# A change to a kernel

A Trainium2 kernel in raw Bass. Each change is traced through the code before it is run; then its result is given, and at the end why.

## The inputs

From the reference program:

~~~python
D_MODEL = 1024
BATCH = 1
SEQ = 256
DEPTH = 2
NORM_EPS = 1e-6
GLA_HEADS = 4
GLA_DV = D_MODEL // 8
GLA_DK = GLA_DV // 2
GLA_LOWRANK = 16
GLA_TAU = 16.0
GLA_CHUNK = 64
NSA_HEADS = 8
NSA_KV_GROUPS = 2
NSA_HEAD_DIM = D_MODEL // 16
CMP_BLOCK = 32
CMP_STRIDE = 16
CMP_HIDDEN = 4 * NSA_HEAD_DIM
SEL_BLOCK = 64
N_SELECT = 8
WINDOW = 512
Q_BLOCK = 128
D_INNER = 2 * D_MODEL
SSM_HEAD_DIM = 64
SSM_HEADS = D_INNER // SSM_HEAD_DIM
SSM_GROUPS = 4
SSM_STATE = 128
CONV_K = 4
SSM_CHUNK = 64
CONV_CH = D_INNER + 2 * SSM_GROUPS * SSM_STATE
FFN_DENSE = ((8 * D_MODEL // 3 + 127) // 128) * 128
N_EXPERTS = 8
TOP_K = 2
FFN_EXPERT = 7 * D_MODEL // 2
N_EVEN = (DEPTH + 1) // 2
N_ODD = DEPTH // 2
HYB_SPLITS = (GLA_HEADS * GLA_DK, GLA_HEADS * GLA_DK, GLA_HEADS * GLA_DV, GLA_LOWRANK, GLA_HEADS * GLA_DV,
              NSA_HEADS * NSA_HEAD_DIM, 6 * NSA_KV_GROUPS * NSA_HEAD_DIM, 3 * NSA_HEADS)
HYB_IN = sum(HYB_SPLITS)
SSM_SPLITS = (D_INNER, CONV_CH, SSM_HEADS)
def setup_inputs(seed=0):
    out = dict(first_inputs(seed))
    for name, value in second_inputs(seed + 1).items():
        if name != "x":
            out[name + "_2"] = value
    return out
def setup_inputs(seed=0):
    import zlib
    import numpy as np
    out = dict(_drawn_inputs(seed))
    spreads = {}
    factors = {'gla_gk_bias': 5.297,
     'nsa_cmp_pe': 4.675,
     'ssm_conv_b': 4.262,
     'ssm_d': 2.986,
     'pre_norm_gain_2': 2.835,
     'post_norm_gain_2': 3.711,
     'b_ada_2': 2.973}
    for name, (base, spread) in spreads.items():
        noise = np.random.default_rng([zlib.crc32(name.encode()), seed]).standard_normal(out[name].shape)
        drawn = base * np.exp(spread * noise) if base else spread * noise
        out[name] = __import__('jax').numpy.asarray(drawn.astype(out[name].dtype))
    for name, factor in factors.items():
        out[name] = (out[name] * factor).astype(out[name].dtype)
    return out
~~~

## The kernel

This version passes the check below. Parts that the changes do not touch are left out, as marked.

~~~python
import math
import numpy as np
import concourse.bass as bass
from concourse import mybir
from contextlib import ExitStack
F32 = mybir.dt.float32
I32 = mybir.dt.int32
ALU = mybir.AluOpType
ACT = mybir.ActivationFunctionType
AX = mybir.AxisListType
D = 1024
T = 256
NT = 2
KD = 8
EPS = 1e-6
NEG = -1e30
SLOT = 4096
RING = 4
DENSE_TILES = 22
EXPERT_TILES = 28
N_EXP = 8
CAP = 96
HYB_ITEMS = (512, 512, 512, 512, 512, 296)
SSM_BLOCKS = 10
INV_2PI = 1.0 / (2.0 * math.pi)
MAGIC = 12582912.0
PI_PARTS = (6.28125, 1.93500518798828125e-3, 3.01991598e-7, 1.1e-14)
def const_layout():
    widths = [
        ("ident", 128), ("triu", 128), ("glam", 128), ("scanm", 256), ("dist", 512),
        ("cmpb", 240), ("cmpm", 240), ("dil", 512), ("caus", 512), ("iota", 8), ("freq", 8),
        ("ones", 128), ("striu", 128), ("iotac", CAP),
    ]
    at, out = 0, {}
    for name, width in widths:
        out[name] = (at, width)
        at += width
    return out, at
def param_layout():
    widths = [("c", 8), ("c2", 8)]
    widths += [(f"b{i}", 24) for i in range(6)] + [(f"n{i}", 8) for i in range(6)]
    widths += [("post0", 8), ("post1", 8), ("fnorm", 8), ("glan", 1), ("gkb", 2), ("convw", 96), ("convb", 24), ("gnorm", 16), ("pe", 32)]
    at, out = 0, {}
    for name, width in widths:
        out[name] = (at, width)
        at += width
    return out, at
def units(tiles):
    return [(f, min(4, tiles - f)) for f in range(0, tiles, 4)]
class Program:
    NAMES = ("tensor", "vector", "scalar", "gpsimd", "sync")
    def __init__(self, nc, ctx, sems):
        self.nc, self.ctx, self.sems = nc, ctx, sems
        self.marks = {}
        self.queue = {n: [] for n in self.NAMES}
        self.sem = {n: self.semaphore(f"s_{n}") for n in self.NAMES[:4]}
        self.count = {n: 0 for n in self.NAMES[:4]}
    def semaphore(self, name):
        if name not in self.sems:
            self.sems[name] = self.ctx.enter_context(self.nc.semaphore(name))
        return self.sems[name]
    def enter_branch(self, flag):
        self.fence()
        self.outer = (self.queue, self.sem, self.count, flag)
        self.queue = {n: [] for n in self.NAMES}
        self.sem = {n: self.semaphore(f"b_{n}") for n in self.NAMES[:4]}
        self.count = {n: 0 for n in self.NAMES[:4]}
    def leave_branch(self):
        self.fence()
        inner = self.queue
        self.queue, self.sem, self.count, flag = self.outer
        for n in self.NAMES:
            self.queue[n].append(([], (flag, inner[n]), "branch"))
    def put(self, name, build, waits, signal=True):
        if signal:
            self.count[name] += 1
        self.queue[name].append((flat(waits), build, (self.sem[name], 1) if signal else None))
        return (self.sem[name], self.count[name])
    def pe(self, build, *waits, signal=True):
        return self.put("tensor", build, waits, signal)
    def dve(self, build, *waits):
        return self.put("vector", build, waits)
    def act(self, build, *waits):
        return self.put("scalar", build, waits)
    def pool(self, build, *waits):
        return self.put("gpsimd", build, waits)
    def dma(self, name, channel, out, in_, *waits):
        channel[1] += 16
        self.queue[name].append((flat(waits), lambda e: e.dma_start(out, in_), (channel[0], 16)))
        return (channel[0], channel[1])
    def channel(self, name):
        return [self.semaphore(name), 0]
    def fence(self):
        marks = [(self.sem[n], self.count[n]) for n in self.NAMES[:4]]
        for n in self.NAMES[:4]:
            self.queue[n].append((flat(marks), None, None))
        return marks
    def emit(self):
        with self.nc.Block() as block:
            for name in self.NAMES:
                self.emit_engine(block, name)
    def emit_engine(self, block, name):
        def walk(eng, steps):
            seen = {}
            for waits, build, update in steps:
                for s, v in waits:
                    if v > seen.get(s.name, 0):
                        eng.wait_ge(s, v)
                        seen[s.name] = v
                if update == "branch":
                    flag, inner = build
                    value = eng.value_load(flag, min_val=0, max_val=2 * T)
                    with eng.If(value > 0):
                        walk(eng, inner)
                elif build is not None:
                    ins = build(eng)
                    if update is not None:
                        ins.then_inc(*update)
        {"tensor": block.tensor, "vector": block.vector, "scalar": block.scalar,
         "gpsimd": block.gpsimd, "sync": block.sync}[name](lambda eng: walk(eng, self.queue[name]))
def flat(waits):
    out = []
    for w in waits:
        if w is None:
            continue
        if isinstance(w, list):
            out += flat(w)
        else:
            out.append(w)
    return out
class Slots:
    def __init__(self, bufs):
        self.bufs, self.last, self.at = bufs, [[] for _ in bufs], 0
    def take(self):
        i = self.at % len(self.bufs)
        self.at += 1
        return i, self.bufs[i], self.last[i]
    def give(self, i, *tokens):
        self.last[i] = list(tokens)
class Ring:
    def __init__(self, P, slots, order):
        self.P, self.slots, self.order = P, slots, order
        self.asked, self.ready = [], {}
        if order is not None:
            self.chan = [P.channel(f"s_w{i}") for i in range(len(slots))]
            for n in range(len(slots)):
                self.load(n, None)
    def load(self, n, after):
        if self.order is None or n >= len(self.order):
            return
        i = n % len(self.slots)
        src, width = self.order[n]
        self.ready[n] = self.P.dma("sync", self.chan[i], self.slots[i][:, 0:width], src, after)
    def next(self, src, width=SLOT):
        n = len(self.asked)
        self.asked.append((src, width))
        return n, self.slots[n % len(self.slots)], self.ready.get(n)
    def done(self, n, *tokens):
        self.load(n + len(self.slots), list(tokens))
class Reload:
    def __init__(self, P, slots, tag):
        self.P, self.slots, self.n = P, slots, 0
        self.chan = [P.channel(f"s_r{i}") for i in range(len(slots))]
        base = tag
        for i, c in enumerate(self.chan):
            c[1] = P.marks.get((base, i), 0)
        self.free = [None for _ in slots]
        self.tag = tag
    def next(self, src, width=SLOT):
        i = self.n % len(self.slots)
        self.n += 1
        ready = self.P.dma("sync", self.chan[i], self.slots[i][:, 0:width], src, self.free[i])
        self.P.marks[self.tag + 1, i] = self.chan[i][1]
        return i, self.slots[i], ready
    def done(self, i, *tokens):
        self.free[i] = list(tokens)
def pipeline(n, stages, lag):
    for i in range(n + lag * (len(stages) - 1)):
        for s, stage in enumerate(stages):
            if 0 <= i - lag * s < n:
                stage(i - lag * s)
def model(nc, d, out):
    with ExitStack() as ctx:
        build_model(nc, d, out, ctx)
def build_model(nc, d, out, ctx):
    CL, CW = const_layout()
    PL, PW = param_layout()
    def sb(name, shape, dt=F32):
        return ctx.enter_context(nc.sbuf_tensor(name, shape, dt))
    cst = sb("cst", [128, CW])
    par = sb("par", [128, PW])
    small = sb("small", [128, 672])
    X = sb("X", [128, NT, D])
    hT = sb("hT", [128, KD, T])
    macc = sb("macc", [128, 3 * D])
    mods = sb("mods", [128, 6, 24])
    gate_bc = sb("gate_bc", [128, D])
    aT = sb("aT", [128, 2, 4, T])
    sil = sb("sil", [128, 2, T])
    st = sb("st", [128, 64])
    postok = sb("postok", [128, 2], I32)
    ring_mem = [sb(f"ring{i}", [128, SLOT]) for i in range(RING)]
    ARENA = 19500
    arena = sb("arena", [128, ARENA])
    banks = [ctx.enter_context(nc.psum_tensor(f"ps{i}", [128, 512], F32)) for i in range(8)]
    d_dtw = sb("dtw", [128, 8, 32])
    cs = sb("cs", [128, 4, 16])
    flag = sb("flag", [128, 1], I32)
    sems = {}
    def schedule(order):
        P = Program(nc, ctx, sems)
        def C(name):
            a, w = CL[name]
            return cst[:, a:a + w]
        def V(name):
            a, w = PL[name]
            return par[:, a:a + w]
        ident, triu, ones = C("ident"), C("triu"), C("ones")
        class Arena:
            def __init__(self):
                self.at = 0
            def reset(self):
                self.at = 0
            def get(self, *shape):
                n = int(np.prod(shape))
                assert self.at + n <= ARENA, (self.at, n)
                ap = arena[:, self.at:self.at + n]
                self.at += n
                if len(shape) == 2:
                    ap = ap.rearrange("p (a b) -> p a b", b=shape[1])
                elif len(shape) == 3:
                    ap = ap.rearrange("p (a b c) -> p a b c", b=shape[1], c=shape[2])
                return ap
        AR = Arena()
        first = P.channel("s_first")
        for dst, src in ((cst[:, :], d["cst"]), (par[:, :], d["par"]), (small[:, :], d["small"]),
                         (X[:, :, :], d["x"].rearrange("(t p) n -> p t n", p=128)),
                         (postok[:, :], d["pos"]), (d_dtw[:, :, :], d["dtw"])):
            tok = P.dma("sync", first, dst, src)
        loaded = tok
        ring = Ring(P, ring_mem, order)
        P.queue["tensor"].append((flat([loaded]), None, None))
        P.queue["vector"].append((flat([loaded]), None, None))
        P.queue["scalar"].append((flat([loaded]), None, None))
        P.queue["gpsimd"].append((flat([loaded]), None, None))
        cmp2 = small[:, 0:256].rearrange("p (j h n) -> p j h n", j=2, h=2)
        gkup = small[0:16, 256:512]
        rows32 = small[:, 512:608].rearrange("p (a n) -> p a n", a=3)
        PB = Slots(banks)
        class Hold:
            def __init__(self, n):
                self.n = n
                self.bufs = PB.bufs[-n:]
                self.last = PB.last[-n:]
                PB.bufs, PB.last = PB.bufs[:-n], PB.last[:-n]
            def back(self):
                PB.bufs = PB.bufs + self.bufs
                PB.last = PB.last + self.last
        def copy_on(which, out_, in_, *waits):
            if which == 0:
                return P.dve(lambda e: e.tensor_copy(out_, in_), *waits)
            return P.act(lambda e: e.activation(out_, in_, ACT.Copy), *waits)
        def tt(out_, a, b, op, *waits):
            return P.dve(lambda e: e.tensor_tensor(out_, a, b, op), *waits)
        def stt(out_, a, s, b, op0, op1, *waits):
            return P.dve(lambda e: e.scalar_tensor_tensor(out=out_, in0=a, scalar=s, in1=b, op0=op0, op1=op1), *waits)
        def ts(out_, a, s1, s2, op0, op1, *waits):
            if op1 is None:
                return P.dve(lambda e: e.tensor_scalar(out_, a, s1, None, op0), *waits)
            return P.dve(lambda e: e.tensor_scalar(out_, a, s1, s2, op0, op1), *waits)
        def recip(out_, a, *waits):
            return P.dve(lambda e: e.reciprocal(out_, a), *waits)
        def actf(out_, in_, f, *waits, bias=0.0, scale=1.0, accum=None):
            if accum is None:
                return P.act(lambda e: e.activation(out_, in_, f, bias=bias, scale=scale), *waits)
            return P.act(lambda e: e.activation(out_, in_, f, bias=bias, scale=scale, accum_out=accum), *waits)
        def mm(out_, a, b, start, stop, *waits, signal=False):
            return P.pe(lambda e: e.matmul(out_, a, b, start=start, stop=stop, skip_group_check=True),
                        *waits, signal=signal)
        def tr(out_, in_, n, *waits):
            return P.pe(lambda e: e.transpose(out_, in_, ident[0:n, 0:n]), *waits)
        def rsqrt(y, v, t0, *waits):
            a = actf(t0, v, ACT.Ln, *waits)
            a = actf(y, t0, ACT.Exp, a, scale=-0.5)
            b = tt(t0, y, v, ALU.mult, a)
            b = tt(t0, t0, y, ALU.mult, b)
            b = ts(t0, t0, -0.5, 1.5, ALU.mult, ALU.add, b)
            return tt(y, y, t0, ALU.mult, b)
        ex = st[:, 0:16]
        sc = st[:, 16:32]
        cc = par[:, 0:16]
        t = actf(ex, cc, ACT.Exp, scale=-1.0)
        t = ts(ex, ex, 1.0, None, ALU.add, None, t)
        t = recip(ex, ex, t)
        t_sc = tt(sc, cc, ex, ALU.mult, t)
        macc_free = [t_sc]
        mod_tok = {}
        def adaln_steps(i):
            col = 16 + (8 if i >= 4 else 0)
            prev = [None]
            def step(k):
                n, w, ready = ring.next(d["mod"][i][k * 128:(k + 1) * 128, :], 3 * D)
                s = st[:, col + k:col + k + 1]
                wv = w[:, 0:3 * D]
                if k == 0:
                    tok = ts(macc[:, :], wv, s, None, ALU.mult, None, ready, list(macc_free))
                else:
                    tok = stt(macc[:, :], wv, s, macc[:, :], ALU.mult, ALU.add, ready, prev[0])
                prev[0] = tok
                ring.done(n, tok)
            def last():
                bi, bank, free = PB.take()
                for j in range(24):
                    tok = mm(bank[:, j:j + 1], macc[:, j * 128:(j + 1) * 128], ones[:, 0:1], True, True,
                             prev[0], free, signal=(j == 23))
                macc_free[:] = [tok]
                m = mods[:, i, :]
                t1 = tt(m, bank[:, 0:24], V(f"b{i}"), ALU.add, tok)
                PB.give(bi, t1)
                t2 = stt(m[:, 8:16], m[:, 8:16], 1.0, V(f"n{i}"), ALU.add, ALU.mult, t1)
                if i >= 4:
                    t1 = tt(m[:, 16:24], m[:, 16:24], V(f"post{i - 4}"), ALU.mult, t1)
                mod_tok[i] = [t1, t2]
            return [lambda k=k: step(k) for k in range(KD)] + [last]
        background = [step for i in range(6) for step in adaln_steps(i)]
        left = list(background)
        def bg(n=1):
            for _ in range(n):
                if left:
                    left.pop(0)()
        def need_mod(i):
            while i not in mod_tok:
                bg()
        def row_bc(dst, cols, n, *waits):
            toks = []
            for c in range(0, n, 4):
                m = min(4, n - c)
                bi, bank, free = PB.take()
                for j in range(m):
                    tok = mm(bank[:, j * 128:(j + 1) * 128], cols[:, c + j:c + j + 1].broadcast_to([128, 128]), ident, True, True,
                             free, *waits, signal=(j == m - 1))
                toks.append(copy_on(1, dst[:, c * 128:(c + m) * 128], bank[:, 0:m * 128], tok))
                PB.give(bi, toks[-1])
            return toks
# ... lines 345 to 371 left out
        def start_phase():
            P.fence()
            AR.reset()
        def feat(w, n, c, bank_ap, m, *waits):
            wv = w[:, 0:8 * n].rearrange("p (k n) -> p k n", k=8)
            for k in range(KD):
                tok = mm(bank_ap, wv[:, k, c:c + m], hT[:, k, :], k == 0, k == 7, *waits, signal=(k == 7))
            return tok
        def tokm(w, n, c, m, t, bank_ap, *waits):
            wv = w[:, 0:8 * n].rearrange("p (k n) -> p k n", k=8)
            for k in range(KD):
                tok = mm(bank_ap, hT[:, k, t * 128:(t + 1) * 128], wv[:, k, c:c + m], k == 0, k == 7, *waits, signal=(k == 7))
            return tok
        def silu_(dst, src, tmp, *waits):
            return actf(dst, src, ACT.Silu, *waits)
        def turn(src, dst, n, *waits, scale=None):
            ends = []
            for k in range(0, n, 2):
                bi, bank, free = PB.take()
                for j in range(2):
                    for t in range(NT):
                        p = tr(bank[:, j * 256 + t * 128:j * 256 + (t + 1) * 128],
                               src[:, t, (k + j) * 128:(k + j + 1) * 128], 128, free, *waits)
                o_, i_ = dst[:, k:k + 2, :], bank[:, :].rearrange("p (a b) -> p a b", a=2)
                if scale is None:
# ... lines 397 to 402 left out
        def out_proj(mT, tiles, src, *waits):
            n_items = tiles // 4
            H = Hold(4)
            for it in range(n_items):
                n, w, ready = ring.next(src[it, :, :])
                wv = w[:, :].rearrange("p (k n) -> p k n", k=4)
                for kk in range(4):
# ... lines 410 to 417 left out
        def add_gated(i, H, tok, tmp):
            gt = row_bc(gate_bc[:, :], mods[:, i, 16:24], 8)
            for t in range(NT):
                for c in range(2):
                    s = slice(c * 512, (c + 1) * 512)
                    a = tt(tmp[:, 2 * t + c, :], H.bufs[2 * t + c][:, :], gate_bc[:, s], ALU.mult, tok, gt)
                    tt(X[:, t, s], X[:, t, s], tmp[:, 2 * t + c, :], ALU.add, a)
                    H.last[2 * t + c] = [a]
            H.back()
        def attend(branches, pairs, finish):
# ... lines 428 to 433 left out
            H = Hold(2)
# ... lines 435 to 490 left out
        def hybrid():
# ... lines 492 to 507 left out
            def hyb_next(m):
                at = off[0]
                off[0] += 8 * m
                bg()
                return ring.next(d["hyb_w_in"][:, at:at + 8 * m], 8 * m)
# ... lines 513 to 567 left out
            S = AR.get(2, 128)
# ... lines 569 to 673 left out
            for j in range(2):
                src = kc2 if j == 0 else vc2
                n, w, ready = ring.next(d["cmp_w1"][j, :, :])
                wv = w[:, :].rearrange("p (m n) -> p m n", m=16)
                bi, bank, free = PB.take()
                for hh in range(2):
                    for m in range(16):
                        rhs = src[:, :, 2 * m:2 * m + 16 * 14 + 1:16]
                        mm(bank[:, hh * 32:hh * 32 + 30], wv[:, m, hh * 128:(hh + 1) * 128], rhs, m == 0, m == 15, ready, free)
                    for m in range(16):
# ... lines 684 to 755 left out
            def hp_(h):
                return slice(64 * (h // 4), 64 * (h // 4) + 64)
# ... lines 758 to 764 left out
            def finish(b, t, bank, sums, toks):
                r = recip(sums, sums, toks)
                r = tt(sums, sums, gb[:, t, 1 + b:24:3], ALU.mult, r)
                a = tt(tmpo[t], bank[:, :].rearrange("p (h n) -> p h n", h=8), sums.unsqueeze(2).broadcast_to([128, 8, 64]),
                       ALU.mult, r, otok[t])
                otok[t] = tt(ob[t], ob[t], tmpo[t], ALU.add, a, ob_tok[t])
                ob_tok[t] = otok[t]
                return [a]
# ... lines 773 to 782 left out
        def ffn(gu, down_, tiles, after_h, load=None):
            load = load or ring
            us = units(tiles)
            H = Hold(4)
            aslots = Slots([aT[:, i, :, :] for i in range(2)])
            sslots = Slots([sil[:, i, :] for i in range(2)])
            state = {}
            def up(u):
                f, nt = us[u]
                ai, ab, afree = aslots.take()
                ends = []
                for it in range(nt // 2):
                    n, w, ready = load.next(gu[f // 2 + it, :, :])
                    for q in range(2):
                        bi, bank, free = PB.take()
                        feat(w, 512, q * 128, bank[:, 0:256], 128, ready, free, after_h)
                        p = feat(w, 512, 256 + q * 128, bank[:, 256:512], 128)
                        si, sl, sfree = sslots.take()
                        a = actf(sl, bank[:, 0:256], ACT.Silu, p, sfree)
                        m = tt(ab[:, 2 * it + q, :], sl, bank[:, 256:512], ALU.mult, a, afree)
                        sslots.give(si, m)
                        PB.give(bi, m)
                        ends.append(m)
                    load.done(n, p)
                state[u] = (ai, ab, ends)
            def down(u):
                if load is ring:
                    bg(3)
                f, nt = us[u]
                ai, ab, ends = state.pop(u)
                n, w, ready = load.next(down_[u * 128:(u + 1) * 128, 0:nt * D], nt * D)
                wv = w[:, :].rearrange("p (k n) -> p k n", k=4)
                for kk in range(nt):
                    k = f + kk
                    for t in range(NT):
                        for c in range(2):
                            tok = mm(H.bufs[2 * t + c][:, :], ab[:, kk, t * 128:(t + 1) * 128], wv[:, kk, c * 512:(c + 1) * 512],
                                     k == 0, k == tiles - 1, ready, ends, H.last[2 * t + c],
                                     signal=(kk == nt - 1 and t == 1 and c == 1))
                load.done(n, tok)
                aslots.give(ai, tok)
                return tok
            up(0)
            for u in range(len(us)):
                if u + 1 < len(us):
                    up(u + 1)
                tok = down(u)
            return H, tok
        def dense():
            start_phase()
            h = norm_mod(1)
            H, tok = ffn(d["dense_gu"], d["dense_down"], DENSE_TILES, h)
            add_gated(1, H, tok, AR.get(4, 512))
        def moe():
# ... lines 837 to 863 left out
                b = P.dve(lambda e, l=l: e.max_index(i8, m8, l), a, prev)
                b = P.dve(lambda e: e.tensor_copy(f8, i8), b)
                c = tt(wk[:, 0:1], m8[:, 1:2], m8[:, 0:1], ALU.subtract, a, prev)
                c = actf(wk[:, 1:2], wk[:, 0:1], ACT.Exp, c)
                c = ts(wk[:, 2:3], wk[:, 1:2], 1.0, None, ALU.add, None, c)
                c = recip(wk[:, 3:4], wk[:, 2:3], c)
                c = tt(wk[:, 4:5], wk[:, 1:2], wk[:, 3:4], ALU.mult, c)
                g, sl = gt[:, t, :], sel[:, t, :]
                x1 = ts(oh, C("iota"), f8[:, 1:2], None, ALU.is_equal, None, b, prev)
                x2 = ts(sl, C("iota"), f8[:, 0:1], None, ALU.is_equal, None, b)
                x3 = ts(g, sl, wk[:, 3:4], None, ALU.mult, None, x2, c)
                x3 = stt(g, oh, wk[:, 4:5], g, ALU.mult, ALU.add, x1, x3)
                x2 = tt(sl, sl, oh, ALU.add, x3)
                prev = [x2]
                gates.append(x2)
            bi, bank, free = PB.take()
            mm(bank[:, 0:8], C("striu"), sel[:, 0, :], True, True, gates, free)
            mm(bank[:, 8:16], C("striu"), sel[:, 1, :], True, False)
            p = mm(bank[:, 8:16], ones, sel[:, 0, :], False, True, signal=True)
            pf, sf, of = (v.rearrange("p t n -> p (t n)") for v in (posm, sel, over))
            a = stt(pf, bank[:, 0:16], 1.0, sf, ALU.add, ALU.mult, p)
            PB.give(bi, a)
            pos_tok = ts(pf, pf, -1.0, None, ALU.add, None, a)
            a = ts(of, pf, float(CAP), None, ALU.is_ge, None, pos_tok)
            r = P.dve(lambda e: e.tensor_reduce(wk[:, 5:6], of, AX.X, ALU.add), a, prev)
            a = tt(of, of, gt.rearrange("p t n -> p (t n)"), ALU.mult, r)
            bi, bank, free = PB.take()
            p = mm(bank[:, 0:1], ones, wk[:, 5:6], True, True, r, free, signal=True)
            fl = P.dve(lambda e: e.tensor_copy(flag[:, :], bank[:, 0:1]), p)
            PB.give(bi, fl)
            disp = Slots([AR.get(NT, CAP) for _ in range(2)])
            comb = Slots([AR.get(NT, CAP) for _ in range(2)])
            combT = Slots([AR.get(NT, 128) for _ in range(2)])
            hgs = Slots([AR.get(KD, CAP) for _ in range(2)])
            aslots = Slots([aT[:, i, :, 0:CAP] for i in range(2)])
            sslots = Slots([AR.get(2 * CAP) for _ in range(3)])
            ysT = AR.get(8, CAP)
            ysb = AR.get(D)
            state = {}
            acc_tok = [[zero, zero], [zero, zero]]
            ys_free = [None, None]
            us = units(EXPERT_TILES)
            def gather(e_):
                di, dm, dfree = disp.take()
                a = [ts(dm[:, t, :], C("iotac"), posm[:, t, e_:e_ + 1], None, ALU.is_equal, None, pos_tok, dfree) for t in range(NT)]
                ci, cm, cfree = comb.take()
                b = [ts(cm[:, t, :], C("iotac"), posm[:, t, e_:e_ + 1], gt[:, t, e_:e_ + 1], ALU.is_equal, ALU.mult,
                        pos_tok, cfree) for t in range(NT)]
                hi, hg, hfree = hgs.take()
                ends = []
                for q in range(2):
                    bi, bank, free = PB.take()
                    for j in range(4):
                        k = 4 * q + j
                        for t in range(NT):
                            p = mm(bank[:, j * CAP:(j + 1) * CAP], xn[:, t, k * 128:(k + 1) * 128], dm[:, t, :], t == 0, t == 1,
                                   a, free, h, signal=(j == 3 and t == 1))
                    es = [actf(hg[:, 4 * q + j, :], bank[:, j * CAP:(j + 1) * CAP], ACT.Identity, p, hfree,
                               bias=mods[:, 3, 4 * q + j:4 * q + j + 1], scale=mods[:, 3, 8 + 4 * q + j:9 + 4 * q + j])
                          for j in range(4)]
                    PB.give(bi, *es)
                    ends += es
                disp.give(di, p)
                bi, bank, free = PB.take()
                for t in range(NT):
                    p = tr(bank[0:CAP, t * 128:(t + 1) * 128], cm[:, t, :], 128, b, free)
                comb.give(ci, p)
                ti, ct, tfree = combT.take()
                c = copy_on(1, ct[0:CAP, :, :], bank[0:CAP, 0:256].rearrange("p (t n) -> p t n", t=2), p, tfree)
                PB.give(bi, c)
                state[e_] = (hi, hg, ends, ti, ct, c)
            def up(e_, u):
                f, nt = us[u]
                hi, hg, hend = state[e_][0:3]
                ai, ab, afree = aslots.take()
                ends = []
                for it in range(nt // 2):
                    n, w, ready = ring.next(d["moe_gu"][e_ * 14 + f // 2 + it, :, :])
                    wv = w[:, :].rearrange("p (k n) -> p k n", k=8)
                    bi, bank, free = PB.take()
                    for q in range(4):
                        for k in range(KD):
                            p = mm(bank[:, q * CAP:(q + 1) * CAP], wv[:, k, q * 128:(q + 1) * 128], hg[:, k, :], k == 0, k == 7,
                                   ready, free, hend, signal=(q == 3 and k == 7))
                    ring.done(n, p)
                    si, sl, sfree = sslots.take()
                    a = actf(sl, bank[:, 0:2 * CAP], ACT.Silu, p, sfree)
                    m = tt(ab[:, 2 * it:2 * it + 2, :], sl.rearrange("p (a n) -> p a n", a=2),
                           bank[:, 2 * CAP:4 * CAP].rearrange("p (a n) -> p a n", a=2), ALU.mult, a, afree)
                    sslots.give(si, m)
                    PB.give(bi, m)
                    ends.append(m)
                if u == len(us) - 1:
                    hgs.give(hi, p)
                state[e_, u] = (ai, ab, ends)
            H = Hold(2)
            def down(e_, u):
                f, nt = us[u]
                ai, ab, ends = state.pop((e_, u))
                n, w, ready = ring.next(d["moe_down"][(e_ * 7 + u) * 128:(e_ * 7 + u + 1) * 128, :])
                wv = w[:, :].rearrange("p (k n) -> p k n", k=4)
                for kk in range(nt):
                    for dt in range(8):
                        y = H.bufs[dt // 4][:, (dt % 4) * CAP:(dt % 4 + 1) * CAP]
                        tok = mm(y, wv[:, kk, dt * 128:(dt + 1) * 128], ab[:, kk, :], f + kk == 0 and dt % 4 == 0,
                                 f + kk == EXPERT_TILES - 1 and dt % 4 == 3, ready, ends, H.last[0], H.last[1],
                                 signal=(kk == nt - 1 and dt == 7))
                ring.done(n, tok)
                aslots.give(ai, tok)
                if u == len(us) - 1:
                    cs_ = []
                    for q in range(2):
                        c = copy_on(q, ysT[:, 4 * q:4 * q + 4, :], H.bufs[q][:, 0:4 * CAP].rearrange("p (a n) -> p a n", a=4),
                                    tok, ys_free[0])
                        H.last[q] = [c]
                        cs_.append(c)
                    state[e_, "y"] = cs_
            def scatter(e_):
                cs_ = state.pop((e_, "y"))
                ti, ct, c = state.pop(e_)[3:6]
                es = []
                for q in range(2):
                    bi, bank, free = PB.take()
                    for j in range(4):
                        p = tr(bank[0:CAP, j * 128:(j + 1) * 128], ysT[:, 4 * q + j, :], 128, cs_, free)
                    es.append(copy_on(q, ysb[0:CAP, q * 512:(q + 1) * 512], bank[0:CAP, :], p, ys_free[1]))
                    PB.give(bi, es[-1])
                ys_free[0] = p
                for t in range(NT):
                    for cc in range(2):
                        s = slice(cc * 512, (cc + 1) * 512)
                        bi, bank, free = PB.take()
                        p = mm(bank[:, :], ct[0:CAP, t, :], ysb[0:CAP, s], True, True, es, c, free, signal=True)
                        a = tt(acc[:, t, s], acc[:, t, s], bank[:, :], ALU.add, p, acc_tok[t][cc])
                        acc_tok[t][cc] = a
                        PB.give(bi, a)
                combT.give(ti, p)
                ys_free[1] = p
            steps = [(e_, u) for e_ in range(N_EXP) for u in range(len(us))]
            gather(0)
            up(0, 0)
            for i, (e_, u) in enumerate(steps):
                if i + 1 < len(steps):
                    up(*steps[i + 1])
                if u == 4 and e_ + 1 < N_EXP:
                    gather(e_ + 1)
                if u == 0 and e_ > 0:
                    scatter(e_ - 1)
                down(e_, u)
            scatter(N_EXP - 1)
            H.back()
            P.enter_branch(flag[0:1, 0:1])
            PB.last = [[] for _ in PB.last]
            own = [arena[:, ARENA - (i + 1) * SLOT:ARENA - i * SLOT] for i in range(2)]
            assert AR.at <= ARENA - 2 * SLOT
            last = {(t, c): None for t in range(NT) for c in range(2)}
            for e_ in range(N_EXP):
                gi, di = e_ * 14, e_ * 7 * 128
                H, tok = ffn(d["moe_gu"][gi:gi + 14, :, :], d["moe_down"][di:di + 7 * 128, :], EXPERT_TILES, None, Reload(P, own, e_))
                for t in range(NT):
                    for c in range(2):
                        s = slice(c * 512, (c + 1) * 512)
                        a = stt(acc[:, t, s], H.bufs[2 * t + c][:, :], over[:, t, e_:e_ + 1], acc[:, t, s], ALU.mult, ALU.add,
                                tok, last[t, c])
                        last[t, c] = a
                        H.last[2 * t + c] = [a]
                H.back()
                P.fence()
            P.leave_branch()
            PB.last = [[] for _ in PB.last]
            gtk = row_bc(gate_bc[:, :], mods[:, 3, 16:24], 8)
            for t in range(NT):
                a = tt(acc[:, t, :], acc[:, t, :], gate_bc[:, :], ALU.mult, gtk, acc_tok[t])
                tt(X[:, t, :], X[:, t, :], acc[:, t, :], ALU.add, a)
        def mamba():
            start_phase()
            h = norm_mod(2)
            P.fence()
            AR.reset()
            z = AR.get(NT, 2048)
            x = AR.get(NT, 2048)
            BC = AR.get(8, T)
            Bm = AR.get(4, 128)
            dtb = AR.get(NT, 32)
            a_ = AR.get(NT, 32)
            cum = AR.get(NT, 32)
            ecum = AR.get(32)
            dte = AR.get(32)
            sp = AR.get(NT, 32)
            sp2 = AR.get(NT, 32)
            base = AR.at
            raw = Slots([AR.get(T + 3) for _ in range(3)])
            cv = Slots([AR.get(T) for _ in range(3)])
            tmpz = Slots([AR.get(512) for _ in range(2)])
            for j in range(4):
                bg()
                n, w, ready = ring.next(d["ssm_w_in"][j, :, :])
                for t in range(NT):
                    bi, bank, free = PB.take()
                    p = tokm(w, 512, 0, 512, t, bank[:, :], ready, free)
                    zi, zt, zfree = tmpz.take()
                    e1 = silu_(z[:, t, j * 512:(j + 1) * 512], bank[:, :], zt, p, zfree)
                    tmpz.give(zi, e1)
                    PB.give(bi, e1)
                ring.done(n, p)
            cw = V("convw").rearrange("p (f k) -> p f k", k=4)
            zero = []
            for r in raw.bufs:
                zero.append(P.dve(lambda e, r=r: e.memset(r[:, 0:3], 0.0)))
            wdt = None
            for j in range(6):
                bg(2)
                n, w, ready = ring.next(d["ssm_w_in"][4 + j, :, :])
                for q in range(4):
                    f = 4 * j + q
                    bi, bank, free = PB.take()
                    p = feat(w, 512, q * 128, bank[:, 0:256], 128, ready, free)
                    ri, r, rfree = raw.take()
                    c0 = copy_on(1, r[:, 3:T + 3], bank[:, 0:256], p, rfree, zero)
                    PB.give(bi, c0)
                    ci, c, cfree = cv.take()
                    dst = BC[:, f - 16, :] if f >= 16 else c
                    b = ts(dst, r[:, 0:T], cw[:, f, 0:1], V("convb")[:, f:f + 1], ALU.mult, ALU.add, c0, cfree)
                    for k in range(1, 4):
                        b = stt(dst, r[:, k:k + T], cw[:, f, k:k + 1], dst, ALU.mult, ALU.add, b)
                    tz = r[:, 3:T + 3]
                    b = silu_(dst, dst, tz, b)
                    raw.give(ri, b)
                    if f < 16:
                        b2, bk2, free2 = PB.take()
                        for t in range(NT):
                            p2 = tr(bk2[:, t * 128:(t + 1) * 128], c[:, t * 128:(t + 1) * 128], 128, b, free2)
                        cv.give(ci, p2)
                        cp = copy_on(1, x[:, :, f * 128:(f + 1) * 128], bk2[:, 0:256].rearrange("p (a b) -> p a b", a=2), p2)
                        PB.give(b2, cp)
                    else:
                        cv.give(ci, *cfree)
                ring.done(n, p)
            dw = d_dtw
            for t in range(NT):
                bi, bank, free = PB.take()
                for k in range(KD):
                    p = mm(bank[:, 0:32], hT[:, k, t * 128:(t + 1) * 128], dw[:, k, :], k == 0, k == 7, free, signal=(k == 7))
                s1, s2 = sp[:, t, :], sp2[:, t, :]
                b = tt(s1, bank[:, 0:32], rows32[:, 0, :], ALU.add, p)
                PB.give(bi, b)
                b2_ = ts(s2, s1, -1.0, None, ALU.mult, None, b)
                b2_ = tt(s2, s1, s2, ALU.max, b2_)
                b2_ = actf(s2, s2, ACT.Exp, b2_, scale=-1.0)
                b2_ = actf(s2, s2, ACT.Ln, b2_, bias=1.0)
                b2_ = stt(dtb[:, t, :], s1, 0.0, s2, ALU.max, ALU.add, b2_)
                ea = actf(s2, rows32[:, 1, :], ACT.Exp, b2_)
                stt(a_[:, t, :], dtb[:, t, :], -1.0, s2, ALU.mult, ALU.mult, b2_, ea)
            P.fence()
            bi, bank, free = PB.take()
            for t in range(NT):
                p = mm(bank[:, t * 32:(t + 1) * 32], triu, a_[:, t, :], True, True, free, signal=True)
            p = mm(bank[:, 64:96], ones, a_[:, 0, :], True, True, signal=True)
            c = copy_on(0, cum[:, :, :], bank[:, 0:64].rearrange("p (a b) -> p a b", a=2), p)
            e1 = tt(dte, bank[:, 64:96], cum[:, 0, :], ALU.subtract, c)
            e1 = actf(dte, dte, ACT.Exp, e1)
            e1 = tt(dte, dte, dtb[:, 0, :], ALU.mult, e1)
            e2 = actf(ecum, cum[:, 1, :], ACT.Exp, c)
            PB.give(bi, e1, c)
            bi, bank, free = PB.take()
            for g in range(4):
                p = tr(bank[:, g * 128:(g + 1) * 128], BC[:, g, 0:128], 128, free)
            c2 = copy_on(1, Bm, bank[:, :].rearrange("p (a b) -> p a b", a=4), p)
            PB.give(bi, c2)
            P.fence()
            AR.at = base
            xd = Slots([AR.get(8, 64) for _ in range(2)])
            xe = Slots([AR.get(8, 64) for _ in range(2)])
            cbm = Slots([AR.get(128) for _ in range(2)])
            Mt = Slots([AR.get(8, 128) for _ in range(2)])
            Sg = AR.get(4, 512)
            yo = AR.get(8, 64)
            y = AR.get(8, 64)
            ss = AR.get(8)
            rr = AR.get(8)
            t8 = AR.get(8)
            ssq = None
            gprev = []
            yo_free = None
            y_free = None
            s_tok = {}
            for t in range(NT):
                for g in range(4):
                    tsl = slice(t * 128, (t + 1) * 128)
                    xg = x[:, t, g * 512:(g + 1) * 512].rearrange("p (r n) -> p r n", r=8)
                    gs = slice(8 * g, 8 * g + 8)
                    di, xdt, dfree = xd.take()
                    a = tt(xdt, xg, dtb[:, t, gs].unsqueeze(2).broadcast_to([128, 8, 64]), ALU.mult, dfree)
                    bi, bank, free = PB.take()
                    p = mm(bank[:, 0:128], BC[:, g, tsl], BC[:, 4 + g, tsl], True, True, free, signal=True)
                    ci, cb, cfree = cbm.take()
                    c = tt(cb, bank[:, 0:128], triu, ALU.mult, p, cfree)
                    PB.give(bi, c)
                    mi, M, mfree = Mt.take()
                    args = []
                    for q in range(2):
                        bi, bank, free = PB.take()
                        for r in range(4):
                            hh = 8 * g + 4 * q + r
                            p = mm(bank[:, r * 128:(r + 1) * 128], a_[:, t, hh:hh + 1].broadcast_to([128, 128]), triu, True, True,
                                   free, signal=(r == 3))
                        for r in range(4):
                            hh = 8 * g + 4 * q + r
                            args.append(ts(M[:, 4 * q + r, :], bank[:, r * 128:(r + 1) * 128], cum[:, t, hh:hh + 1], 0.0,
                                           ALU.subtract, ALU.min, p, mfree))
                        PB.give(bi, args[-1])
                    e = actf(M, M, ACT.Exp, args)
                    m = tt(M, M, cb.unsqueeze(1).broadcast_to([128, 8, 128]), ALU.mult, e, c)
                    cbm.give(ci, m)
# ... lines 1178 to 1180 left out
                    Mt.give(mi, p)
                    xd.give(di, p)
                    bv = bank[:, :].rearrange("p (r n) -> p r n", r=8)
                    y0 = tt(y, xg, rows32[:, 2, gs].unsqueeze(2).broadcast_to([128, 8, 64]), ALU.mult, y_free)
# ... lines 1185 to 1290 left out
                def finish(b, t, bank, sums, tk):
                    r = recip(sums, sums, tk)
                    a = tt(fs, bank[:, :].rearrange("p (h n) -> p h n", h=8), sums.unsqueeze(2).broadcast_to([128, 8, 64]),
                           ALU.mult, r, mprev[0])
                    mprev[0] = tt(mix[:, t, off:off + 512], fs.rearrange("p h n -> p (h n)"), g[:, t, :], ALU.mult, a)
                    return [a]
                def hs(h):
                    return slice(64 * (h % 2), 64 * (h % 2) + 64)
# ... lines 1299 to 1326 left out
        def final_norm():
            start_phase()
            ld = row_bc(gate_bc[:, :], V("fnorm"), 8)
            sq = AR.get(NT, D)
            ss, v, y, t0 = st[:, 32:34], st[:, 34:36], st[:, 36:38], st[:, 38:40]
            toks = [actf(sq[:, t, :], X[:, t, :], ACT.Square, accum=ss[:, t:t + 1]) for t in range(NT)]
            b = ts(v, ss, 1.0 / D, EPS, ALU.mult, ALU.add, toks)
            b = rsqrt(y, v, t0, b)
            for t in range(NT):
                stt(X[:, t, :], X[:, t, :], y[:, t:t + 1], gate_bc[:, :], ALU.mult, ALU.mult, b, ld)
        dbg = d.get("dbg")
        dchan = P.channel("s_dbg") if dbg is not None else None
        def dump(i, src=None):
            if dbg is None:
                return
            marks = P.fence()
            t = P.dma("sync", dchan, dbg[i].rearrange("(t p) n -> p t n", p=128), X[:, :, :] if src is None else src, marks)
            for n_ in P.NAMES:
                P.queue[n_].append(([t], None, None))
        stop = d.get("stop", 99)
        stages = [hybrid, dense, mamba, moe]
        for i_, f in enumerate(stages):
            if i_ < stop:
                f()
                dump(i_)
        if stop > 4:
# ... lines 1353 to 1357 left out
            second(1, rope)
        marks = P.fence()
        fin = P.channel("s_out")
        t = P.dma("sync", fin, out.rearrange("(t p) n -> p t n", p=128), X[:, :, :], marks)
        P.queue["sync"].append(([t], None, None))
        if stop <= 4:
            for n_ in list(ring.ready):
                P.queue["sync"].append(([ring.ready[n_]], None, None))
        if order is not None:
            P.emit()
        return ring.asked
    schedule(schedule(None))
def constants():
    CL, CW = const_layout()
    c = np.zeros((128, CW), np.float32)
    def put(name, a):
        at, w = CL[name]
        c[:, at:at + w] = np.asarray(a, np.float32).reshape(128, w)
# ... lines 1376 to 1378 left out
    put("striu", p[:, None] < p[None, :])
    put("iotac", np.broadcast_to(np.arange(CAP), (128, CAP)))
    up = p[:, None] <= p[None, :]
    put("triu", up)
# ... lines 1383 to 1404 left out
def fm(v):
    return np.asarray(v).reshape(-1, 128).T
def by_k(w):
    return w.reshape(8, 128, -1).transpose(1, 0, 2)
def gu_items(w, tiles):
    g = w.reshape(8, 128, 2, tiles // 2, 256)
    return g.transpose(3, 1, 0, 2, 4).reshape(tiles // 2, 128, SLOT)
def down_items(w, tiles):
    n = (tiles + 3) // 4
    t = w.reshape(tiles, 128, D)
    if tiles % 4:
        t = np.concatenate([t, np.zeros((4 * n - tiles, 128, D), w.dtype)])
    return t.reshape(n, 4, 128, D).transpose(0, 2, 1, 3).reshape(n * 128, SLOT)
def layout(i):
# ... lines 1419 to 1457 left out
    a["ssm_w_out"] = down_items(g["ssm_w_out"][0], 16).reshape(4, 128, SLOT)
    a["moe_gu"] = np.concatenate([gu_items(g["moe_w_gu"][0, e], EXPERT_TILES) for e in range(N_EXP)])
    a["moe_down"] = np.concatenate([down_items(g["moe_w_down"][0, e], EXPERT_TILES) for e in range(N_EXP)])
    a["w_in2"] = np.concatenate([g["w_in_2"][l].reshape(8, 128, 8, 512).transpose(2, 1, 0, 3).reshape(8, 128, SLOT) for l in range(2)])
    a["w_out2"] = np.concatenate([down_items(g["w_out_2"][l], 8).reshape(2, 128, SLOT) for l in range(2)])
    return {n: np.ascontiguousarray(v) for n, v in a.items()}
def kernel(_dbg=False, _stop=99, **inputs):
# ... lines 1465 to 1470 left out
    d = {n: nc.dram_tensor(f"in_{n}", a.shape, _mybir.dt.from_np(a.dtype), kind="ExternalInput").ap() for n, a in laid.items()}
    d["mod"] = [d[f"mod{j}"] for j in range(6)]
    out = nc.dram_tensor("out", (T, D), F32, kind="ExternalOutput").ap()
    if _dbg:
        d["dbg"] = nc.dram_tensor("dbg", (8, T, D), F32, kind="ExternalOutput").ap()
# ... lines 1476 to 1480 left out
~~~

## The check

Each version is built for the chip and then run in the instruction-level simulator with its race detector on. The run must end, and the outputs must be finite and agree with the reference within bounds. A version can fail by a data race, a semaphore race, a deadlock, NaN or inf, wrong values, a read of memory that it has not written, or a refusal by the build. The simulator fills memory that was never written with NaN and refuses most reads of bytes that still belong to an earlier tile.

## Change 1, to the kernel above

~~~diff
--- before.py
+++ after.py
@@ -19,7 +19,7 @@
 DENSE_TILES = 22
 EXPERT_TILES = 28
 N_EXP = 8
-CAP = 96
+CAP = 48
 HYB_ITEMS = (512, 512, 512, 512, 512, 296)
 SSM_BLOCKS = 10
 INV_2PI = 1.0 / (2.0 * math.pi)
~~~

### Trace

1. The diff has one hunk: `CAP` 96 to 48. It resizes `iotac`, `disp`, `comb`, `combT` (rows only), `hgs`, `sslots`, `ysT`, the used part of `aT`, the column offsets `j * CAP` in the PSUM banks, the partition range `0:CAP`, and the threshold `float(CAP)` that feeds `over` and `flag`. No semaphore or queue is renamed.

2. Do the shapes hold? In `up`, four groups of 48 columns fill 192 of 512. In `down`, `y` takes 4*48 = 192 columns per held bank, and `start` is set only at `dt % 4 == 0` of the first k. The Trainium skill's PSUM page says first_mm clears the bits of the whole bank for the quadrants written, so the other three groups overwrite first and add afterwards. All eight outputs span 128 partitions. This closes.

3. Do 48 partitions break the scatter? The transpose writes `bank[0:48, ...]`, the copy writes `ysb[0:48]`, and the matmul reads `ct[0:48]` and `ysb[0:48]`. Every byte read was written. Operands start at partition 0. The arena shrinks, so `assert AR.at <= ARENA - 2 * SLOT` (11308) only becomes easier.

4. Does dispatch stay right? `posm` is rank or -1, `iotac` covers 0..47, and ranks of 48 or more match no slot. They go to `over` by `is_ge`, times the gate. The split is complete in arithmetic, provided the branch runs correctly.

5. Does the branch run? There are 256 tokens with two selections each, 512 assignments. Capacity is 8*48 = 384, so at least 128 overflow whatever the router draws. `flag` is at least 128 and at most 512, within `max_val=2 * T`. The branch is certain. At 96 the capacity was 768, so the branch could have been skipped entirely; its passing status gives no evidence about this path.

6. Is the `flag` read ordered on sync? `fence` covers only `NAMES[:4]`, so sync is not fenced. However, sync's later ring loads wait for tensor tokens from expert items, and tensor reuses the bank that `PB.give(bi, fl)` guarded. The flag write precedes those tokens. This closes.

7. Inside the branch, the two slots are `own[0]` and `own[1]`. Each expert has seven units. Loads: items 0,1 for up(0); then for u=0..5 two gu items and one down item, 2..19; then item 20 for down(6). Even items use slot 0, odd items slot 1. In the middle, item 10 waits for `free[0]`, the token of item 8. That is sound.

8. What happens between experts? Expert 0 ends with item 18 (slot 0, up(6)), item 19 (slot 1, down(5)) and item 20 (slot 0, down(6)). Item 20 waits for item 18's token. Expert 1 builds a new `Reload(P, own, e_)`, whose constructor sets `self.free = [None for _ in slots]`. Its first `next` issues `P.dma("sync", ..., self.free[i])` with no wait, into slot 0.

9. Does anything else hold sync there? The `P.fence()` after `H.back()` appends waits to `NAMES[:4]` only: tensor, vector, scalar, gpsimd. `marks` carries only the semaphore count: slot 0 had 11 loads, so 176, and slot 1 had 10, so 160. It adds no wait. Thus sync issues expert 0's item 20 into `own[0]` and directly expert 1's item 0 into the same bytes.

10. Could queue order save it? The Trainium skill's DMA page states that two DMAs through the same engine are not ordered in their writes, and only the completion semaphore orders them. Both DMAs write the full 4096 columns. Tensor also reads item 20 through `wv` in down(6), while nothing keeps item 0 from overwriting it. Slot 1 has the same fault: expert 1's item 1 does not wait for the down(5) reads of item 19. The race recurs at all seven expert boundaries.

11. The semaphore `s_r0` also has two DMAs in flight: tensor's wait for 176 can be filled partly by increments of the next load. That is a semaphore race too, but the unordered second write to `own[0]` is met as the DMA is issued, before the wait is a matter. Wrong values could follow as well.

12. The omitted parts of `moe`, and `norm_mod`, do not alter `Reload` or `fence`. Ranking: the forced overflow branch makes the cross-expert overwrite of `own[0]` certain on every schedule, then the shared `s_r0` count, then wrong values. The forecast is a data race between the first and second expert of the fallback.

Verdict before the run: it fails with a data race (chance of passing: 7 in 100).

### Result

The version failed with a data race.

~~~text
RaceCondition: Single-core race (core 0)
WRITE(arena) without proper synchronization with prior op WRITE(arena) that updates s_r0 to 176, but this WRITE only waited on s_r0 >= 160. Both are SDMA packets (numbered per (queue, engine) ring, over the whole run, in the order their producers registered them): prior is packets on HWDGE queue of SP (qSPDynamicHW) engines 0,1,2,3,4,5,6,7,8,9,10,11,12,13,14,15 (#287 on engine 0); current is packets on HWDGE queue of SP (qSPDynamicHW) engines 0,1,2,3,4,5,6,7,8,9,10,11,12,13,14,15 (#288 on engine 0): same ring (engine 0), but no packet from #287 up to (not including) #288 carries DMB or WB, and [cut]
Prior Instruction I-20019 :  SP DMACopy wait:S[b_tensor]>=61 out=[dt.float32@arena_set+15404:[[19500, 128], [1, 4096]]] in=[dt.float32@in_moe_down_set+3145728:[[4096, 128], [1, 4096]]] queue=qSPDynamicHW mode=Copy oob_is_err=True cce_op=AluOpType.bypass single_packet=False ant_dge_precooked=True  update:S[s_r0]+=16
Current Instruction I-20020 :  SP DMACopy out=[dt.float32@arena_set+15404:[[19500, 128], [1, 4096]]] in=[dt.float32@in_moe_gu_set+7340032:[[4096, 128], [1, 4096]]] queue=qSPDynamicHW mode=Copy oob_is_err=True cce_op=AluOpType.bypass single_packet=False ant_dge_precooked=True  update:S[s_r0]+=16
~~~

## Trying a fix

Steps 8 to 10: I-20019 is expert 0's last `moe_down` load into `own[0]` at 15404, raising `s_r0` to 176; I-20020 is expert 1's first `moe_gu` load, unwaited. A repair must carry `free` across experts; one `Reload` for the whole branch does so for both slots.

~~~diff
--- before.py
+++ after.py
@@ -1017,8 +1017,9 @@
             own = [arena[:, ARENA - (i + 1) * SLOT:ARENA - i * SLOT] for i in range(2)]
             assert AR.at <= ARENA - 2 * SLOT
+            spill = Reload(P, own, 0)
             last = {(t, c): None for t in range(NT) for c in range(2)}
             for e_ in range(N_EXP):
                 gi, di = e_ * 14, e_ * 7 * 128
-                H, tok = ffn(d["moe_gu"][gi:gi + 14, :, :], d["moe_down"][di:di + 7 * 128, :], EXPERT_TILES, None, Reload(P, own, e_))
+                H, tok = ffn(d["moe_gu"][gi:gi + 14, :, :], d["moe_down"][di:di + 7 * 128, :], EXPERT_TILES, None, spill)
                 for t in range(NT):
                     for c in range(2):
~~~

Each load after a slot's first now waits for the `b_tensor` token of that slot's last reader, which itself waited for the earlier load. Twenty-one items per expert make the slots swap roles between experts; 168 loads raise each semaphore to 1344, against 1408 and 1280 before. Tokens stay valid because the branch keeps one set of counts. The main risk is a later fault in the fallback's left-out inputs, such as `hT`, never reached before. A pass is likely. Chance of passing: 86 in 100.

The patched version passed the check.

The pass confirms that keeping `free` across experts cures the fault, with `CAP` still 48; the patched version was not run on a chip. Each added wait is needed, and no safe overlap is given up. The forecast's "never reached before" is false: the failing run had already passed `feat` reads of `hT` in expert 0. That risk guessed at left-out lines. That a repair "must carry `free`" is too strict: a wait by sync on the marks of the `P.fence()` that ends each expert would also order these loads. The `Reload` constructor still empties `free`, so a second instance over the same slots would need one of the two, or another wait that puts sync behind the last readers of the slots.

## Why change 1 failed

The deciding rule comes from the Trainium skill's DMA page: two DMAs on one queue are not ordered in their writes, and only the completion semaphore orders them, waited on directly or, as in the patched version, through the token of the tensor reader. A carried count in `P.marks` adds no wait.

At `CAP` 96 only the skipped branch could protect these lines, with `flag` zero; 48 makes it run. A chip could compute wrong values too: weights could be overwritten before or while they are read (not run).

The trace in hindsight. Steps 8 and 9 decided it and hold: the empty `free` list and a fence that omits sync. Step 5 made the branch certain, and step 10 supplied the ordering rule. Recounting gives 21 items per expert and seven boundaries.

The result confirms the pair on `own[0]`. The slot 1 overlap of step 10 follows from the code but is not named by the message. The shared `s_r0` count of step 11 is likewise unreported; the patched version lacks both, since each reload there waits for the tensor reader of the previous load. No printed run shows directly that `flag` was zero at `CAP` 96, though the pass is consistent with it.

To carry over. When a capacity constant shrinks, compare total slots with total assignments to see whether a fallback branch must now run (uneven use can start it even with slots to spare), then trace that branch afresh. Where a buffer-ring object is rebuilt per iteration, check that the release tokens survive as well as the semaphore counts, or that a fence covers the queue that issues the DMAs.
